# A change to a kernel

A Trainium2 kernel in Tile. Each change is traced through the code before it is run; then its result is given, and at the end why.

## The inputs

From the reference program:

~~~python
D_MODEL = 1024
BATCH = 1
SEQ = 512
DEPTH = 1
D_MIX = D_MODEL
N_MIXERS = 4
GROUP_W = D_MIX // N_MIXERS
HEAD_DIM = 64
N_HEADS_G = GROUP_W // HEAD_DIM
SSD_STATE = 128
SSD_CONV = 4
SSD_CHUNK = 128
RWKV_DECAY_LORA = 32
RWKV_A_LORA = 32
RWKV_GATE_LORA = 64
RWKV_GN_EPS = 64e-5
GLA_DK = GROUP_W // 2
GLA_HEAD_K = GLA_DK // N_HEADS_G
GLA_GATE_LORA = 16
GLA_GATE_TAU = 16.0
GLA_CHUNK = 64
MLSTM_CONV = 4
MLSTM_CHUNK = 64
N_EXPERTS = 32
TOP_K = 4
D_EXPERT = D_MODEL
SWIGLU_LIMIT = 7.0
SWIGLU_ALPHA = 1.702
EXPERT_BLOCK = 128
PLE_DIM = 256
DEEPNORM_ALPHA = (2 * DEPTH) ** 0.25
DEEPNORM_BETA = (8 * DEPTH) ** -0.25
LN_EPS = 1e-5
NORM_EPS = 1e-5
SSD_SPLITS = (GROUP_W, GROUP_W, SSD_STATE, SSD_STATE, N_HEADS_G)
RWKV_SPLITS = (GROUP_W, GROUP_W, GROUP_W, RWKV_DECAY_LORA, RWKV_A_LORA, RWKV_GATE_LORA)
GLA_SPLITS = (GLA_DK, GLA_DK, GROUP_W, GLA_GATE_LORA, GROUP_W)
MLSTM_SPLITS = (GROUP_W, GROUP_W, GROUP_W, N_HEADS_G, N_HEADS_G, GROUP_W)
~~~

The reference program's inputs, by name, type and shape:

~~~text
x: float32 [1, 512, 1024]
p: float32 [1, 1, 512, 256]
w_in: float32 [1, 1024, 3484]
w_out: float32 [1, 1024, 1024]
ln1_g: float32 [1, 1024]
ln1_b: float32 [1, 1024]
ssd_conv_w: float32 [1, 4, 512]
ssd_conv_b: float32 [1, 512]
ssd_a_log: float32 [1, 4]
ssd_dt_bias: float32 [1, 4]
ssd_d: float32 [1, 4]
ssd_norm_g: float32 [1, 256]
rwkv_mu: float32 [1, 896]
rwkv_w0: float32 [1, 256]
rwkv_w_up: float32 [1, 32, 256]
rwkv_a0: float32 [1, 256]
rwkv_a_up: float32 [1, 32, 256]
rwkv_g_up: float32 [1, 64, 256]
rwkv_k_k: float32 [1, 256]
rwkv_k_a: float32 [1, 256]
rwkv_r_k: float32 [1, 4, 64]
rwkv_ln_g: float32 [1, 256]
rwkv_ln_b: float32 [1, 256]
gla_gate_up: float32 [1, 16, 128]
gla_gate_b: float32 [1, 128]
gla_norm_g: float32 [1, 256]
mlstm_conv_w: float32 [1, 4, 512]
mlstm_conv_b: float32 [1, 512]
mlstm_i_b: float32 [1, 4]
mlstm_f_b: float32 [1, 4]
mlstm_norm_g: float32 [1, 256]
router_w: float32 [1, 1024, 32]
router_b: float32 [1, 32]
exp_w_gu: float32 [1, 32, 1024, 2048]
exp_b_gu: float32 [1, 32, 2048]
exp_w_down: float32 [1, 32, 1024, 1024]
exp_b_down: float32 [1, 32, 1024]
ple_gate_w: float32 [1, 1024, 1024]
ple_proj: float32 [1, 256, 1024]
ln2_g: float32 [1, 1024]
ln2_b: float32 [1, 1024]
~~~

## The kernel

This version passes the check below. Parts that the changes do not touch are left out, as marked.

~~~python
import math
from contextlib import ExitStack
import concourse.bass as bass
import concourse.tile as tile
from concourse import mybir
from concourse._compat import with_exitstack
F32 = mybir.dt.float32
F32R = mybir.dt.float32r
BF = mybir.dt.bfloat16
I32 = mybir.dt.int32
U32 = mybir.dt.uint32
AF = mybir.ActivationFunctionType
ALU = mybir.AluOpType
PSUM = bass.MemoryType.PSUM
# ... lines 15 to 17 left out
D = 1024
E = 32
NT = 4
KT = 8
C0 = math.exp(-0.5)
SLOTS = {"rb": 14, "xh": 8, "wr": 2, "wh": 2, "wl": 2, "zb": 4, "zc": 7, "yy": 2, "rc": 4, "rd": 6, "mc": 5, "md": 4}
BANKS = {"r": 2, "o": 1, "p": 2, "m": 3}
RING2 = 8
RING3, XG, AB = 8, 2, 2
NS = 3
BIG = 18
TURN = [0, 1] + sorted(range(2, 32), key=lambda r: (r - 1.5) / (BIG - 2) if r < BIG else (r - BIG + 0.7) / (32 - BIG))
GROUPS_OF = [NS if r < BIG else NS - 1 for r in range(32)]
OPT = {"conv": ("sx0",), "lnt": ("vv","va","aa","va"), "lov": ("zb",), "pl": (0,5,8,13,16,21), "pt": (), "em": 20, "wk": 6, "ml": 0, "hold": 0, "gm": (0,), "pe": 0, "order": "SABZDIgvLqmoM", "wm": (10,8,0), "bn": (), "ad": (), "rb": (2,0,3), "pf": {(0,1):15}, "ex": 4, "xq": 1, "aq": 1,  "ap": 2, "t1": (8,8), "pa": 1,  "op": ((2,1),(0,))}
# ... lines 32 to 34 left out
BI = {n: i for i, n in enumerate(BLOCKS)}
GROUPS = ["sz", "go", "mv", "gv", "mo"]
GI = {n: i for i, n in enumerate(GROUPS)}
PV = {}
def _pv(name, n):
    PV[name] = (sum(w for _, w in PV.values()), n)
# ... lines 41 to 43 left out
NPV = sum(w for _, w in PV.values())
@with_exitstack
def tile_hybrid_trunk(ctx: ExitStack, tc: tile.TileContext, A, out, dbg=None):
    nc = tc.nc
    v, s, g, pe, sy = nc.vector, nc.scalar, nc.gpsimd, nc.tensor, nc.sync
    const = ctx.enter_context(tc.tile_pool(name="const", bufs=1))
    dram = ctx.enter_context(tc.tile_pool(name="dram", bufs=1, space=DRAM))
# ... lines 51 to 59 left out
    x1d = dram.tile([T, D], F32, name="x1d")
    accd = dram.tile([T, D], F32, name="accd")
    ovt = dram.tile([128, E + 2], F32, name="ovt")
    ove = dram.tile([128, 1], I32, name="ove")
    R = {
# ... lines 65 to 67 left out
        "biasd": dram.tile([96, 3 * D], BF, name="biasd"),
        "sel": const.tile([96, E], BF, name="sel"),
        "iota": const.tile([128, 128], BF, name="iota"), "iotas": {NS: const.tile([128, 4, 32 * NS], BF, name="iotas")},
        "row": const.tile([128, 1], F32, name="row"), "own": const.tile([96, 1], F32, name="own"),
        "e32": const.tile([128, E], F32, name="e32"), "onb": const.tile([128, 128], BF, name="onb"), "trib": const.tile([128, 128], BF, name="trib"), "auxi": const.tile([128, NT, 2], BF, name="auxi"), "mx": const.tile([128, NT, 8], F32, name="mx"), "oh": const.tile([128, NT, 4, E], BF, name="oh"),
    }
    rbp = ctx.enter_context(tc.tile_pool(name="rbp", bufs=1, side="right"))
    with ExitStack() as mix:
        mixers(tc, nc, A, rbp, dram, mix, ctx, ident, ones, tri, x1d, accd, R, dbg)
    if dbg is not None and "acc" not in dbg:
        return
    moe(ctx, tc, nc, A, ident, rbp, R, x1d, accd, ovt, ove, out, dbg)
def _rsqrt(nc, pool, y, x, scale, eps, name):
# ... lines 81 to 83 left out
    if y.shape[-1] == 1:
# ... lines 85 to 87 left out
        for _ in range(3):
# ... lines 89 to 94 left out
    for _ in range(3):
# ... lines 96 to 98 left out
def mixers(tc, nc, A, rbp, dram, mix, ctx, ident, ones, tri, x1d, accd, R, dbg):
    v, s, g, pe, sy = nc.vector, nc.scalar, nc.gpsimd, nc.tensor, nc.sync
    mp = mix.enter_context(tc.tile_pool(name="mp", bufs=1))
    wk = mix.enter_context(tc.tile_pool(name="wk", bufs=1))
    wq = mix.enter_context(tc.tile_pool(name="wq", bufs=1))
    early = ExitStack()
    wrp = ctx.enter_context(tc.tile_pool(name="wrp", bufs=1, side="right"))
    wz = early.enter_context(tc.tile_pool(name="wz", bufs=1, side="right"))
    pg = mix.enter_context(tc.tile_pool(name="pg", bufs=1, space=PSUM))
    def tl(tag, shape, name, dtype=F32):
        return {"rb": rbp, "zb": wz, "zc": wz, "rd": wz, "wr": wrp, "yy": wq, "rc": wq, "mc": wq}.get(tag, wk).tile(shape, dtype, name=name, tag=tag, bufs=SLOTS[tag])
    def ps(tag, name):
        return pg.tile([128, 512], F32, name=name, tag=tag, bufs=BANKS[tag])
    def mm(o, l, r, start=True, stop=True, **kw):
        pe.matmul(o, l, r, start=start, stop=stop, **kw)
    def flat(t):
        return t.rearrange("p a b -> p (a b)")
    W2 = [128, 2, 512]
    def split(src, shape, name, hi="wh", lo="wl", raw="wr"):
        w = tl(raw, shape, name)
# ... lines 119 to 125 stand in the diff
    def warm(n):
        p = ps("m", "warm")
        for _ in range(n):
            mm(p, wt[:, 0:128], wt)
    wt = mp.tile([128, 512], BF, name="wt")
    v.memset(wt, 0.0)
    warm(OPT["wm"][0])
    w0 = wsplit(0)
    x2 = [split(A["xT"][:, 2 * h:2 * h + 2], W2, f"x{h}", "xh", "xh", "zb") for h in range(4)]
    xh, xl = [x[0] for x in x2], [x[1] for x in x2]
    pv = mp.tile([128, NPV], F32, name="pv")
    tv = mp.tile([128, 16], F32, name="tv")
    up = mp.tile([128, 256], F32, name="up")
    gup = mp.tile([128, 128], F32, name="gup")
    gv = mp.tile([128, 4, 256], F32, name="gv")
    for t_, n in ((pv, "pv"), (tv, "tv"), (up, "up")):
        nc.scalar.dma_start(t_, A[n])
    nc.scalar.dma_start(gup[96:112], A["gup"])
    nc.scalar.dma_start(flat(gv), A["gv"].to_broadcast([128, 1024]))
# ... lines 145 to 160 left out
    ris = tl("zb", W2, "ris")
# ... lines 162 to 165 left out
    for q in range(2):
        r = slice(64 * q, 64 * q + 64)
# ... lines 168 to 178 left out
    def proj(name):
        i = BI[name]
        wh, wl = w0 if i == 0 else wsplit(i)
        p = ps("p", "pj")
        n = 0
        for a, b in ((wh, xh), (wl, xh), (wh, xl)):
            for k in range(KT):
                if i == 0 and n in (2, 4, 6):
                    warm(OPT["wm"][1])
# ... lines 188 to 190 left out
    def projt(name):
        i = GI[name]
        w = [split(A["wT"][i, h], [128, 4, 256], "w") for h in range(2)]
        for c in range(NT):
            tk = slice(128 * c, 128 * c + 128)
            p = ps("p", "pt")
            n = 0
            for a, b in ((0, xh), (1, xh), (0, xl)):
                for k in range(KT):
                    mm(p[:, 0:256], b[k // 2][:, k % 2, tk], w[k // 4][a][:, k % 4], start=(n == 0), stop=(n == 3 * KT - 1))
# ... lines 201 to 203 left out
    def finish_tm(name, k, i, y, tag, pt="m"):
# ... lines 205 to 207 left out
        tk = slice(128 * i, 128 * i + 128)
        p = ps(pt, "yT")
# ... lines 210 to 212 left out
        s.activation(yh[:, :, tk], pp_, AF.Copy)
        R["done"] = v.tensor_sub(yl[:, :, tk], pp_, yh[:, :, tk].bitcast(F32)).ins
        if dbg is not None and name in dbg:
            sy.dma_start(dbg[name][128 * i:128 * i + 128], y)
    def rsqrt(y, x, scale, eps, name):
        _rsqrt(nc, mp, y, x, scale, eps, name)
    def shift_mix(p, i, dst):
        s.activation(dst, p, AF.Copy, scale=omu[:, i:i + 1])
        v.scalar_tensor_tensor(dst[:, 1:], p[:, :511], P("mu", i), dst[:, 1:], op0=ALU.mult, op1=ALU.add)
    HP = [(j, p, slice(64 * p, 64 * p + 64)) for j in range(2) for p in range(2)]
    def rwkv():
        lo = tl("rc", [128, 512], "lo")
# ... lines 225 to 250 left out
        ep, em, eex = tl("rb", W2, "ep"), tl("rb", W2, "em"), sgw
        s.activation(ep, cs, AF.Exp, scale=-C0 / 2)
        s.activation(em, cs, AF.Exp, scale=C0 / 2)
# ... lines 254 to 313 left out
        g.iota(iu, pattern=[[-1, 16], [1, 32]], base=0, channel_multiplier=0)
# ... lines 315 to 323 left out
        for t_, src in zip(td, (Tx, Tn)):
# ... lines 325 to 349 left out
        def turned(c):
            tk = slice(64 * c, 64 * c + 64)
            KT_, VU = tl("rd", [128, 256], "KT"), tl("rd", [128, 4, 64], "VU")
            p_ = ps("o", "kT")
            for j in range(2):
                pe.transpose(p_[:, 128 * j:128 * j + 128], KB[j][:, c].rearrange("p a b -> p (a b)"), ident)
                pe.transpose(p_[0:64, 256 + 128 * j:384 + 128 * j], rv_[:, j, tk], ident)
            s.activation(KT_, p_[:, 0:256], AF.Copy)
            s.activation(VU[0:64].rearrange("p a b -> p (a b)"), p_[0:64, 256:512], AF.Copy)
            return KT_, VU
        ahead = turned(0)
        for c in range(8):
# ... lines 362 to 367 left out
            pw = ps("r", "WO")
# ... lines 369 to 378 left out
            pu = ps("r", "U")
# ... lines 380 to 495 left out
    def wide(src, name, tag="mc"):
# ... lines 497 to 512 left out
    def ssd():
# ... lines 514 to 530 left out
        for c in range(NT):
            tk = slice(128 * c, 128 * c + 128)
# ... lines 533 to 580 left out
    def mlstm():
        mq, mk, vm = Z["mq"], Z["mk"], Z["mv"]
        csp, Gr, one, nm = (tl("rc", [128, 512], n) for n in ("csp", "Gr", "one", "nm"))
# ... lines 584 to 586 left out
        v.tensor_tensor_scan(nm, one, Gr, 0.0, op0=ALU.mult, op1=ALU.max)
# ... lines 588 to 592 left out
        for i in reversed(range(NT)):
# ... lines 594 to 634 left out
            v.tensor_reduce(rd[:, 2], h64_(y), axis=mybir.AxisListType.X, op=ALU.add)
# ... lines 636 to 638 left out
            v.tensor_reduce(rd[:, 3], h64_(sq), axis=mybir.AxisListType.X, op=ALU.add)
            rsqrt(rd[:, 4], rd[:, 3], 1.0 / 64, 1e-5, f"mr{i}")
            v.tensor_tensor(h64_(y), h64_(y), b64(rd[:, 4]), op=ALU.mult)
            (v if i in OPT["gm"] else g).tensor_mul(y, y, gv[:, 3])
            finish_tm("y_mlstm", 6, i, y, "rb", "o")
    def gla():
        vg = Z["gv"]
        la, ge, eq = Z["la"], Z["ge"], Z["eq"]
        qb = [tl("zb", [128, 2, 512], f"qb{i}") for i in range(2)]
# ... lines 648 to 650 left out
        for h in range(4):
            r = slice(32 * h, 32 * h + 32)
# ... lines 653 to 662 left out
        s.activation(flat(kdt), p, AF.Copy)
# ... lines 664 to 666 left out
        for c in range(7):
            i, cp = c // 2, c % 2
            r = slice(64 * cp, 64 * cp + 64)
# ... lines 670 to 676 left out
        for c in range(NT):
            tk = slice(128 * c, 128 * c + 128)
            p = ps("m", "ga")
            for i in range(2):
                mm(p[:, 256 * i:256 * i + 256], ki[:, tk], qb[i][:, :, tk])
            at = tl("mc", [128, 4, 128], "at")
            v.tensor_tensor(at, p.rearrange("p (h t) -> p h t", h=4), mbd[:, None].to_broadcast([128, 4, 128]),
                            op=ALU.mult)
            po = ps("m", "go")
            for h in range(4):
                mm(po[:, 64 * h:64 * h + 64], at[:, h], vg[:, c, 64 * h:64 * h + 64], start=(h == 0), stop=(h == 3),
                   skip_group_check=True)
            for cp in range(2):
                if c == 0 and cp == 0:
                    continue
                t64 = slice(128 * c + 64 * cp, 128 * c + 64 * cp + 64)
# ... lines 693 to 700 left out
            v.tensor_reduce(gr[:, 0], h64_(sq), axis=mybir.AxisListType.X, op=ALU.add)
# ... lines 702 to 705 left out
    def biases():
        it = tl("md", [128, 128], "it", I32)
        g.iota(it, pattern=[[1, 128]], base=1, channel_multiplier=0)
        v.tensor_copy(R["iota"], it)
        v.tensor_copy(R["iotas"][NS], R["iota"][:, None, 0:32 * NS].to_broadcast([128, 4, 32 * NS]))
        v.tensor_scalar(i32f, it[:, 0:E], -1.0, None, op0=ALU.add)
        g.iota(it[:, 0:1], pattern=[[1, 1]], base=0, channel_multiplier=1)
        v.tensor_copy(R["row"], it[:, 0:1])
        v.tensor_copy(trib, tri)
        v.tensor_copy(onb, ones)
        for i in range(NT):
            g.memset(R["auxi"][:, i, 0:1], 128.0 * i - EMPTY)
        g.tensor_copy(R["auxi"][:, :, 1:2], R["row"][:, :, None].to_broadcast([128, NT, 1]))
        for q in range(3):
            v.tensor_copy(R["sel"][32 * q:32 * q + 32], ident[32 * q:32 * q + 32, 32 * q:32 * q + 32])
            v.tensor_scalar(R["own"][32 * q:32 * q + 32], R["row"][32 * q:32 * q + 32], 32.0 * q, None, op0=ALU.subtract)
        v.tensor_copy(R["e32"], i32f)
        for c in range(6):
            cc = slice(512 * c, 512 * c + 512)
            b0, bb = tl("mc", [96, 512], "b0"), tl("md", [96, 512], "bb", BF)
            for q in range(3):
# ... lines 727 to 733 stand in the diff
    xt, L = [], {}
    def residual():
        for n in ("ln1_g", "ln1_b"):
            L[n] = tl("xh", [128, D], n)
            sy.dma_start(L[n], A[n].to_broadcast([128, D]))
        L["rw"] = tl("mc", [128, KT, E], "rw")
        sy.dma_start(L["rw"], A["rw"])
        L["lgt"] = tl("md", [128, NT, E], "lgt")
        L["rb"] = mp.tile([128, E], F32, name="rb")
        sy.dma_start(L["rb"], A["rb"].to_broadcast([128, E]))
        lnT = mp.tile([128, 2, KT], F32, name="lnT")
        sy.dma_start(lnT, A["lnT"])
        L["rwg"] = tl("md", [128, KT, E], "rwg")
# ... lines 747 to 753 left out
        v.tensor_add(L["rb"], L["rb"], p[:, 0:E])
        s.activation(L["rs"], p[:, E:2 * E], AF.Copy)
        for i in range(NT):
            xt.append(tl("xh", [128, D], f"xt{i}"))
            sy.dma_start(xt[i], A["xt"][:, i])
            s.activation(xt[i], xt[i], AF.Copy, scale=ALPHA)
    def mixed(p, i, kq, w, first, last):
        tk = slice(128 * i, 128 * i + 128)
        for kk in range(2):
            for y, u in ((0, 0), (1, 0), (0, 1)):
                mm(p, Y[kq][y][:, kk, tk], w[u][:, kk], start=(first and kk + y + u == 0), stop=(last and kk + u == 2))
    def added(p, i, h, total=None):
        hs = slice(512 * h, 512 * h + 512)
# ... lines 767 to 770 left out
    def wout(h, kq, *tags):
        return split(A["wO"][h, kq], [128, 2, 512], "wo", *tags)
    seq = ["rb"] * 7 + ["r2"] * RING2 + ["rb"] * (SLOTS["rb"] - 9) + ["wr"] * 2 + ["r3"] * RING3 + ["rb"] * 2
    room = {**SLOTS, "r2": RING2, "r3": RING3, "pp": NT}
    def raw(look=False):
        n = R["n"]
        if n < len(seq) + OPT["ex"]:
            tag = (seq[:-2] + ["pp"] * OPT["ex"] + seq[-2:])[n]
        else:
            tag = seq[(n - OPT["ex"]) % len(seq)]
        if look:
            return tag, R["at"].get(tag, 0) % room[tag]
        R["n"] += 1
        R["at"][tag] = R["at"].get(tag, 0) + 1
        return R["pools"][tag].tile([128, D], F32, name="w", tag=tag, bufs=room[tag])
    def ahead(n):
        for _ in range(n):
            R["taken"].append(raw(look=True))
            w = raw()
            sy.dma_start(w, A["we"][0, len(R["pre"])])
            R["pre"].append(w)
    R["pre"], R["raw"], R["n"], R["at"], R["taken"] = [], raw, 0, {}, []
    R["peek"] = lambda: raw(look=True)
    def outproj():
        for h in range(2):
            banks = {}
            for n, kqs in enumerate(((2, 1), (0,))):
                w = [wout(h, kq) for kq in kqs]
                ahead(OPT["pf"].get((n, h), 0))
                for i in reversed(range(NT)):
                    if n == 0:
                        banks[i] = ps("pr"[i % 2], "mix")
                    for kq, u in zip(kqs, w):
                        mixed(banks[i], i, kq, u, kq == 2, kq == 0 and not (h == 1 and OPT["hold"]))
                    if n == 1 and not (h == 1 and OPT["hold"]):
                        added(banks[i], i, h)
# ... lines 807 to 815 left out
    def norm1(i):
        for h in range(2):
            if h == 1 and OPT["hold"]:
                p = banks[i]
                mixed(p, i, 3, w3[h], False, True)
            else:
                p = ps("m" if OPT["hold"] else "pr"[(i + h) % 2], "mix")
                mixed(p, i, 3, w3[h], True, True)
            added(p, i, h, st[:, i, h:h + 1])
        v.tensor_scalar(ag[:, i, 0:1], st[:, i, 0:1], st[:, i, 1:2], -1.0 / D, op0=ALU.add, op1=ALU.mult)
        s.activation(mp.tile([128, D], BF, name="dev", tag="SS"), xt[i], AF.Square, bias=ag[:, i, 0:1], accum_out=ag[:, i, 1:2])
        rsqrt(rs[:, i, 0:1], ag[:, i, 1:2], 1.0 / D, 1e-5, f"ln{i}")
    def apply1(i):
        for h in range(2):
            y, hs = xt[i][:, 512 * h:512 * h + 512], slice(512 * h, 512 * h + 512)
# ... lines 831 to 847 left out
    def router(i):
        lgt, oh = L["lgt"], R["oh"]
        xT = tl("xh", [128, KT, 128], "xT")
# ... lines 851 to 859 left out
        v.scalar_tensor_tensor(lgt[:, i], lgt[:, i], rs[:, i, 0:1], L["rb"], op0=ALU.mult, op1=ALU.add)
# ... lines 861 to 864 left out
        with nc.allow_low_precision(reason="sums of one 1 and three 0"):
# ... lines 866 to 887 left out
    todo = {"S": small, "A": xs, "B": bc, "Z": lambda: group("sz", "silu"), "D": ssd, "I": biases, "g": go,
            "v": lambda: group("gv", "value"), "L": gla, "q": qk, "m": mvs, "o": lambda: group("mo", "tanh", "rb"),
            "M": mlstm}
    for c in OPT["order"]:
        todo[c]()
    early.close()
    R["bp"] = ctx.enter_context(tc.tile_pool(name="bp", bufs=1, side="right"))
    R["bias"] = R["bp"].tile([96, 3 * D], BF, name="bias")
    R["ring2"] = ctx.enter_context(tc.tile_pool(name="ring2", bufs=RING2, side="right"))
    R["pools"] = {"rb": rbp, "wr": wrp, "r2": R["ring2"]}
    if late:
# ... lines 899 to 901 left out
        ahead(OPT["pf"].get(3, 0))
        sy.dma_start(R["bias"], R["biasd"])
    if not late:
        return
    for i in reversed(range(NT)):
        norm1(i)
        if OPT["ap"] == 1 and i < NT - 1:
            apply1(i + 1)
        router(i)
        if OPT["ap"] == 0:
            apply1(i)
    for i in {0: (), 1: (0,), 2: (3, 2, 1, 0), 3: (0, 3, 2, 1)}[OPT["ap"]]:
        apply1(i)
    if OPT["aq"] >= 2:
        with tc.issue_after(L["x", 0]):
            for i in reversed(range(OPT["aq"] - 2, NT)):
                s.dma_start(accd[128 * i:128 * i + 128], xt[i])
    ranked(nc, R, ps("r", "rank"), mskb)
def ranked(nc, R, p, mskb, order=lambda m: m):
# ... lines 921 to 930 left out
def moe(ctx, tc, nc, A, ident, rbp, R, x1d, accd, ovt, ove, out, dbg):
    v, s, g, pe, sy = nc.vector, nc.scalar, nc.gpsimd, nc.tensor, nc.sync
    ring2, bias = R["ring2"], R["bias"]
    xp = ctx.enter_context(tc.tile_pool(name="xp", bufs=1))
    xg = [xp.tile([128, D], F32, name=f"xg{i}", tag=f"xg{i}") for i in range(XG)]
    g.memset(xg[0], 0.0)
    ep = ctx.enter_context(tc.tile_pool(name="ep", bufs=1))
    hp = ctx.enter_context(tc.tile_pool(name="hp", bufs=1))
    dp = ctx.enter_context(tc.tile_pool(name="dp", bufs=2))
    R["pools"]["r3"] = ctx.enter_context(tc.tile_pool(name="ring3", bufs=RING3))
    tp = ctx.enter_context(tc.tile_pool(name="tp", bufs=1))
    R["pools"]["pp"] = tp
    ppt = []
    pp = ctx.enter_context(tc.tile_pool(name="pp", bufs=1, space=PSUM))
    def bank(tag, name):
        return pp.tile([128, 512], F32, name=name, tag=tag, bufs={"tr": 2, "gu": 3, "dn": 3}[tag])
    accq = accd.rearrange("t (c n) -> (t c) n", c=4)
    ixt = ep.tile([96, E], I32, name="ixt")
    ixs = ep.tile([128, E, NS], I32, name="ixs")
    gate = ep.tile([128, E, NS], F32, name="gate")
# ... lines 951 to 953 left out
    def onehots(e, pool):
        n = GROUPS_OF[e]
        pt = pool.tile([128, NT, 128 * NS], BF, name="pt")
        for i in range(NT):
            v.tensor_scalar(pt[:, i, 0:128 * n], R["iotas"][n].rearrange("p c t -> p (c t)"),
                            R["rankm"][:, i, e:e + 1], None, op0=ALU.is_equal)
        return pt
    def picked(e, pt, rhs, n, tokens, quarters):
        p = bank("tr", "tr")
        ns, m = GROUPS_OF[e], None
        if quarters:
            for s_ in range(ns):
                for i in range(NT):
                    m = ordered(pe.matmul(p[:, 8 * s_:8 * s_ + n], pt[:, i, s_:128 * ns:ns], rhs(i), start=(s_ == 0 and i == 0),
                                          stop=(s_ == ns - 1 and i == NT - 1), skip_group_check=True))
        x = None
        if tokens:
            for i in range(NT):
                m = ordered(pe.matmul(p[0:32 * ns, 32:34], pt[:, i, 0:32 * ns], rhs(i)[:, 0:2], start=(not quarters and i == 0),
                                      stop=(i == NT - 1), skip_group_check=True))
            t = dp.tile([96, 1], F32, name="tokn")
            v.tensor_scalar(t[0:32 * ns], p[0:32 * ns, 33:34], EMPTY, None, op0=ALU.add)
            x = v.tensor_tensor(ixt[0:32 * ns, e:e + 1], p[0:32 * ns, 32:33], t[0:32 * ns], op=ALU.add)
        if quarters:
            d = dp.tile([128, NS, 5], F32, name="d")
            v.tensor_copy(d[:, 0:ns, 0:n], p[:, 0:8 * ns].rearrange("p (a b) -> p a b", b=8)[:, :, 0:n])
            t = dp.tile([128, NS], F32, name="tok")
            v.tensor_add(t[:, 0:ns], d[:, 0:ns, 0], d[:, 0:ns, 1])
            v.tensor_scalar(ixs[:, e, 0:ns], t[:, 0:ns], 4.0, off, op0=ALU.mult, op1=ALU.add)
            t = dp.tile([128, NS], F32, name="gsum")
            v.tensor_add(t[:, 0:ns], d[:, 0:ns, 2], d[:, 0:ns, 3])
# ... lines 985 to 990 stand in the diff
        return m
    def first():
        m, x = picked(0, onehots(0, dp), lambda i: R["auxi"][:, i], 2, True, False)
        return m.ins, x.ins, load(0)
    eid, eii = ep.tile([128, E], F32, name="eid"), ep.tile([128, E], I32, name="eii")
    sel2, marks = ep.tile([96, E], BF, name="sel2"), ep.tile([128, NT, E], BF, name="marks")
    def listed():
        n = 32 * (NS - 1)
        R["iotas"][NS - 1] = ep.tile([128, 4, n], BF, name="iotas2")
        g.tensor_copy(R["iotas"][NS - 1], R["iota"][:, None, 0:n].to_broadcast([128, 4, n]))
        e32, add = R["e32"], dict(axis=mybir.AxisListType.X, op=ALU.add)
        row = lambda t: t[:, None].to_broadcast([128, E, E])
        col = lambda t: t[:, :, None].to_broadcast([128, E, E])
# ... lines 1004 to 1008 left out
        big = lambda: dp.tile([128, E, E], BF, name="big", bufs=1)
# ... lines 1010 to 1012 left out
        oh = R["oh"].rearrange("p i a e -> p (i a) e")
        t = big()[:, 0:4 * NT]
        v.tensor_tensor(t, oh, pos[:, None].to_broadcast([128, 4 * NT, E]), op=ALU.mult)
# ... lines 1016 to 1018 left out
        with nc.allow_low_precision(reason="sums of one 1 and three 0"):
# ... lines 1020 to 1026 left out
    def gates():
        mx, oh = R["mx"], R["oh2"]
# ... lines 1029 to 1031 left out
        v.tensor_reduce(gs, gt, axis=mybir.AxisListType.X, op=ALU.add)
        v.reciprocal(gs, gs)
        v.scalar_tensor_tensor(gt, gt, 1.0 / ALPHA, gs[:, :, None].to_broadcast([128, NT, 4]), op0=ALU.mult, op1=ALU.mult)
        og = dp.tile([128, NT, 4, E], F32, name="big", bufs=1)
        v.tensor_tensor(og, oh, gt[:, :, :, None].to_broadcast([128, NT, 4, E]), op=ALU.mult)
        gw = ep.tile([128, NT, E], F32, name="gw")
        v.tensor_reduce(gw, og.rearrange("p t a e -> p t e a"), axis=mybir.AxisListType.X, op=ALU.add)
# ... lines 1039 to 1044 left out
    def dispatch(e):
        picked(e, onehots(e, dp), lambda i: R["aux"][:, i, e], 5, e > 0, True)
    def load(e):
        n = 32 * GROUPS_OF[e]
        return g.indirect_dma_start(out=xg[TURN.index(e) % XG][0:n], out_offset=None, in_=x1d,
                                    in_offset=bass.IndirectOffsetOnAxis(ap=ixt[0:n, e:e + 1], axis=0),
                                    bounds_check=T - 1, oob_is_err=False).ins
    ring, kept, waits, place = [], {}, {}, {}
    def unit(tag_of, src):
        if R["pre"]:
            ring.append(R["pre"].pop(0))
# ... lines 1056 to 1059 left out
            return False
        w = R["raw"]()
        if isinstance(src, tuple):
            j, u = src
            if j not in place:
                place[j] = nc.values_load(eii[0:1, TURN[j]:TURN[j] + 1], engines=[mybir.EngineType.SP], min_val=0, max_val=E - 1)
            sy.dma_start(w[:, None], A["we"][bass.ds(place[j], 1), u].rearrange("o p n -> p o n"))
        else:
            sy.dma_start(w, src)
        waits[tag, n] = len(ring)
        ring.append(w)
        return True
    srcs = []
    for e in range(E):
# ... lines 1074 to 1079 stand in the diff
        waits[tag, n] = i
    def pump():
        while len(ring) < len(srcs) and unit(None, srcs[len(ring)]):
            pass
    for i in range(len(srcs)):
        kept[i] = False
    def used(i):
        kept[i] = True
        pump()
    def turned(sources, name):
        p = bank("tr", "tr")
        out = []
        for n, src in enumerate(sources):
            for j in range(2):
                ordered(pe.transpose(p[:, 256 * n + 128 * j:256 * n + 128 * j + 128], src[:, 128 * j:128 * j + 128], ident))
        for n, nm in enumerate(name):
            t = hp.tile([128, 2, 128], F32, name=nm, tag="h", bufs=2 * NS)
            s.activation(t.rearrange("p a b -> p (a b)"), p[:, 256 * n:256 * n + 256], AF.Copy)
            out.append(t)
        return out
    def tokens(j):
        n = 32 * GROUPS_OF[TURN[j]]
        t = hp.tile([128, KT, 96], F32, name="x", tag="x", bufs=2)
        for h in range(2):
            p = bank("tr", "tr")
            for k in range(4):
                c = 512 * h + 128 * k
                ordered(pe.transpose(p[:, n * k:n * k + n], xg[j % XG][0:n, c:c + 128], ident[0:n, 0:n]))
            s.activation(t[:, 4 * h:4 * h + 4, 0:n], p[:, 0:4 * n].rearrange("p (k n) -> p k n", k=4), AF.Copy)
        return t
    def opened(e, tag, o, w):
        p = bank(tag, tag)
        sel = (R["sel"] if e < 2 else sel2)[:, TURN[e]:TURN[e] + 1].to_broadcast([96, 32])
        for c in range(4):
            with tc.issue_after(mm0) if e == 0 else ExitStack():
                ordered(pe.matmul(p[32 * c:32 * c + 32, 0:w], sel, bias[:, o + w * c:o + w * c + w], start=True, stop=False,
                                  tile_position=(0, 32 * c)))
        return p
    def up(p, e, xT, g_, ks, last):
        for k in ks:
            for c in range(4):
                w = ring[base(e) + 2 * k + c // 2][:, 512 * (c % 2):512 * (c % 2) + 512]
                ordered(pe.matmul(p[32 * c:32 * c + 32], xT[:, k, g_:32 * GROUPS_OF[TURN[e]]:GROUPS_OF[TURN[e]]], w,
                                  start=False, stop=(k == KT - 1), tile_position=(0, 32 * c)))
            if last:
                used(base(e) + 2 * k)
                used(base(e) + 2 * k + 1)
    def down(p, e, hT, ks, last):
        m = None
        for k in ks:
            for c in range(4):
                w = ring[base(e) + 16 + k][:, 256 * c:256 * c + 256]
                m = ordered(pe.matmul(p[32 * c:32 * c + 32, 0:256], hT[:, k % 2, 32 * (k // 2):32 * (k // 2) + 32], w,
                                      start=False, stop=(k == KT - 1), tile_position=(0, 32 * c)))
            if last:
# ... lines 1135 to 1141 stand in the diff
        v.scalar_tensor_tensor(b, b, 1.0, a, op0=ALU.add, op1=ALU.mult)
        v.tensor_mul(b, b, c)
        return b
    def put(e, s_, p):
# ... lines 1146 to 1168 stand in the diff
        v.memset(cap[:, 0:BIG], 32.0 * NS)
        v.memset(cap[:, BIG:E], 32.0 * NS - 32)
        v.tensor_sub(over, R["cnt"], cap)
        for b in range(4):
            v.tensor_scalar(fl[:, b], over, 128.0 * b, None, op0=ALU.is_gt)
        f2 = lambda t: t.rearrange("p a b -> p (a b)")
        on = ep.tile([128, 4 * E], F32, name="oon")
        v.memset(on, 1.0)
        v.tensor_tensor_scan(f2(pos), on, f2(fl), 0.0, op0=ALU.mult, op1=ALU.add)
        tot = ep.tile([128, 1], I32, name="otot")
        v.tensor_copy(tot, pos[:, 3, E - 1:E])
        v.tensor_scalar(pos, pos, R["row"], -1.0, op0=ALU.subtract, op1=ALU.add)
        v.scalar_tensor_tensor(M, pos, 0.0, fl, op0=ALU.is_equal, op1=ALU.mult)
        tab = ep.tile([128, E + 2], F32, name="otab")
# ... lines 1183 to 1187 left out
        v.tensor_reduce(tab[:, E:E + 1], f2(M), axis=mybir.AxisListType.X, op=ALU.add)
        idx = M[:, 0]
        v.tensor_mul(idx, eid, tab[:, 0:E])
        v.tensor_reduce(tab[:, E + 1:E + 2], idx, axis=mybir.AxisListType.X, op=ALU.add)
        ei = ep.tile([128, 1], I32, name="oei")
        v.tensor_copy(ei, tab[:, E + 1:E + 2])
        sy.dma_start(ovt, tab)
        sy.dma_start(ove, ei)
        row = ep.tile([1, 128], I32, name="orow")
        sy.dma_start(row, ove.rearrange("p o -> o p"))
        return tot, row
    def overflow(then):
        with tc.tile_pool(name="ov", bufs=1) as ov:
            n = nc.values_load(tot[0:1, 0:1], min_val=0, max_val=24)
            with tc.For_i(0, n, 1) as j:
                e = nc.values_load(row[0:1, bass.ds(j, 1)], engines=[mybir.EngineType.SP], min_val=0, max_val=E - 1)
                tab = ov.tile([128, E + 2], F32, name="tab")
                sy.dma_start(tab, ovt[bass.ds(j, 1)].to_broadcast([128, E + 2]))
# ... lines 1206 to 1209 left out
                v.tensor_reduce(rk[:, :, 0], w32, axis=mybir.AxisListType.X, op=ALU.add)
                v.tensor_scalar(rk[:, :, 0], rk[:, :, 0], tab[:, E:E + 1], None, op0=ALU.subtract)
                for q in range(3):
                    v.tensor_tensor(w32, R["aux"][:, :, :, 2 + q], oneh, op=ALU.mult)
                    v.tensor_reduce(rk[:, :, 1 + q], w32, axis=mybir.AxisListType.X, op=ALU.add)
# ... lines 1215 to 1217 left out
                pt = ov.tile([128, NT, 128], BF, name="pt")
                p = bank("tr", "tr")
                for i in range(NT):
                    v.tensor_scalar(pt[:, i], R["iota"], rk[:, i, 0:1], None, op0=ALU.is_equal)
                    pe.matmul(p[:, 0:5], pt[:, i], ax[:, i], start=(i == 0), stop=(i == NT - 1))
# ... lines 1223 to 1228 left out
                def big(name):
                    return ring2.tile([128, D], F32, name=name, tag="r2", bufs=RING2)
                x = big("x")
                g.memset(x, 0.0)
                g.indirect_dma_start(out=x, out_offset=None, in_=x1d,
                                     in_offset=bass.IndirectOffsetOnAxis(ap=gi_, axis=0),
                                     bounds_check=T - 1, oob_is_err=False)
                def turn_(src, n, name):
                    t = big(name).rearrange("p (k t) -> p k t", t=128)
                    for h in range(n // 4):
                        p = bank("tr", "tr")
                        for k in range(4):
                            pe.transpose(p[:, 128 * k:128 * k + 128], src[:, 512 * h + 128 * k:512 * h + 128 * k + 128],
# ... lines 1242 to 1244 left out
                def product(ps, xT, units, view, o):
                    for k in range(KT):
                        wt = big("wt")
                        sy.dma_start(wt[:, None], A["we"][bass.ds(e, 1), units[k]].rearrange("o p n -> p o n"))
                        for i in range(2):
                            pe.matmul(ps[i], xT[:, k], view(wt, i), start=(k == 0), stop=(k == KT - 1))
                    bb = big("bb")
                    sy.dma_start(bb, A["bias"][bass.ds(e, 1), o:o + D].to_broadcast([128, D]))
                    for i in range(2):
                        t = view(bb, i)
                        v.tensor_add(t, t, ps[i].rearrange("p (c n) -> p c n", n=256))
                    return bb
                gl_ = lambda t, i: t.rearrange("p (c g n) -> p c g n", c=2, g=2)[:, :, i]
                dn_ = lambda t, i: t.rearrange("p (i c n) -> p i c n", i=2, c=2)[:, i]
                xT = turn_(x, KT, "xT")
                act = big("act")
                for h in range(2):
                    ps = [bank("gu", f"gu{i}") for i in range(2)]
                    gl = product(ps, xT, range(h, 16, 2), gl_, D * h)
# ... lines 1264 to 1270 left out
                hT = turn_(act, KT, "hT")
                ps = [bank("dn", f"dn{i}") for i in range(2)]
                y = product(ps, hT, range(16, 24), dn_, 2 * D)
                v.tensor_scalar(y, y, d[:, 3:4], None, op0=ALU.mult)
                g.indirect_dma_start(out=accd, out_offset=bass.IndirectOffsetOnAxis(ap=gi_, axis=0),
                                     in_=y, in_offset=None, compute_op=ALU.add, bounds_check=T - 1, oob_is_err=False)
                then()
    mm0, ix0, ld0 = first()
    pump()
    state["pin"] = True
    xT = tokens(0)
    with tc.issue_after(ix0), tc.issue_after(ld0):
        g.dma_start(accd, x1d)
        for t in xg[1:]:
            g.memset(t, 0.0)
        listed()
    for j in range(E):
# ... lines 1288 to 1309 stand in the diff
                dispatch(r_)
# ... lines 1311 to 1350 stand in the diff
        for h in range(2):
            p = bank("tr", "tr")
            for k in range(4):
                pe.transpose(p[:, 128 * k:128 * k + 128], src[:, 512 * h + 128 * k:512 * h + 128 * k + 128], ident)
            p = p.rearrange("p (k t) -> p k t", t=128)
            s.activation(hi[:, 4 * h:4 * h + 4], p, AF.Copy, scale=ALPHA)
# ... lines 1357 to 1365 stand in the diff
        hs = []
        for i in range(NT):
            hs.append(ring2.tile([128, D], F32, name=f"h{i}", tag="r2", bufs=RING2))
            for n in (slice(0, 512), slice(512, D)):
                hl = sy.dma_start(hs[i][:, n], accd[128 * i:128 * i + 128, n]).ins
            if dbg is not None and "acc" in dbg:
                sy.dma_start(dbg["acc"][128 * i:128 * i + 128], hs[i])
        if not l2:
            l2.extend(xp.tile([128, D], F32, name=n, tag=f"xg{i}") for i, n in enumerate(("l2g", "l2b")))
            for t_, n in zip(l2, ("ln2_g", "ln2_b")):
                with tc.issue_after(hl):
                    sy.dma_start(t_, A[n].to_broadcast([128, D]))
        for i in range(NT):
            hT = transposed(hs[i])
            cuts = [slice(0, 512), slice(512, D)] if i < NT - 1 else [slice(0, 512), slice(512, 768), slice(768, D)]
            st = tl.tile([128, 3, 6], F32, name="st", bufs=2)
            q = None
            for h, n in enumerate(cuts):
                w = n.stop - n.start
                p = bank("gu", "gu")[:, :w]
                with tc.issue_after(q) if i and h else ExitStack():
                    for k in range(KT):
                        (xh, xl), (wh, wl) = [t[:, k] for t in hT], [t[:, n] for t in wg[k]]
                        pe.matmul(p, xh, wh, start=(k == 0), stop=False)
                        pe.matmul(p, xl, wh, start=False, stop=False)
                        q = pe.matmul(p, xh, wl, start=False, stop=(k == KT - 1)).ins
                a = dp.tile([128, 512], F32, name="sg", tag="gs"[h % 2] + "t", bufs=1)[:, :w]
                s.activation(a, p, AF.Sigmoid)
                v.tensor_mul(a, a, ppt[i][:, n])
                v.scalar_tensor_tensor(hs[i][:, n], hs[i][:, n], ALPHA, a, op0=ALU.mult, op1=ALU.add)
                v.bn_stats(st[:, h], hs[i][:, n])
            ag = tl.tile([128, 4], F32, name="ag", bufs=2)
            v.bn_aggr(ag[:, 0:2], st[:, 0:len(cuts)].rearrange("p a b -> p (a b)"))
            _rsqrt(nc, tl, ag[:, 2:3], ag[:, 1:2], 1.0, 1e-5, f"ln2{i}")
            for h in range(2):
                n = slice(512 * h, 512 * h + 512)
                v.scalar_tensor_tensor(hs[i][:, n], hs[i][:, n], ag[:, 0:1], l2[0][:, n], op0=ALU.subtract, op1=ALU.mult)
                v.scalar_tensor_tensor(hs[i][:, n], hs[i][:, n], ag[:, 2:3], l2[1][:, n], op0=ALU.mult, op1=ALU.add)
                sy.dma_start(out[0, 128 * i:128 * i + 128, n], hs[i][:, n])
# ... lines 1405 to 1412 left out
def _lay_out(inp, experts=True):
# ... lines 1414 to 1417 left out
    r["xT"] = x.T.reshape(KT, 128, T).transpose(1, 0, 2)
    r["xt"] = x.reshape(NT, 128, D).transpose(1, 0, 2)
# ... lines 1420 to 1427 left out
    small = np.zeros((D, 128), w.dtype)
# ... lines 1429 to 1449 left out
    r["up"] = np.concatenate([a["rwkv_w_up"][0], a["rwkv_a_up"][0], a["rwkv_g_up"][0]], 0)
# ... lines 1451 to 1453 left out
    for o, n in (("rb", "router_b"), ("ln1_g", "ln1_g"), ("ln1_b", "ln1_b"), ("ln2_g", "ln2_g"), ("ln2_b", "ln2_b")):
        r[o] = a[n]
    r["lnT"] = np.stack([a[n][0].reshape(KT, 128).T for n in ("ln1_g", "ln1_b")], 1)
    bg = a["exp_b_gu"][0].reshape(E, 2, 4, 256).transpose(0, 2, 1, 3).reshape(E, 2 * D)
    r["bias"] = np.concatenate([bg, a["exp_b_down"][0]], 1)
    if experts:
        gu = a["exp_w_gu"][0].reshape(E, KT, 128, 2, 2, 2, 256).transpose(0, 1, 4, 2, 5, 3, 6).reshape(E, 16, 128, D)
        r["we"] = np.concatenate([gu, a["exp_w_down"][0].reshape(E, KT, 128, D)], 1)
    r["pT"] = a["p"][0, 0].T.reshape(2, 128, T).transpose(1, 0, 2).reshape(128, 2 * T)
    r["pproj"] = a["ple_proj"][0].reshape(2, 128, D)
    r["pgw"] = a["ple_gate_w"][0].reshape(KT, 128, D)
    return {k: np.ascontiguousarray(v) for k, v in r.items()}
def kernel(**inputs):
# ... lines 1467 to 1472 left out
    arrays, A = {}, {}
    for name, a in _lay_out({n: inputs[n] for n in _INS}).items():
        arrays[f"in_{name}_dram"] = a
        A[name] = nc.dram_tensor(f"in_{name}_dram", a.shape, _mybir.dt.from_np(a.dtype), kind="ExternalInput").ap()
    outs = []
    for i, (shape, dtype) in enumerate(_OUTS):
        dt = _mybir.dt.from_np(_np.dtype(dtype))
        outs.append(nc.dram_tensor(f"out_{i}_dram", shape, dt, kind="ExternalOutput").ap())
# ... lines 1481 to 1484 left out
~~~

## The check

Each version is built for the chip and then run in the instruction-level simulator with its race detector on. The run must end, and the outputs must be finite and agree with the reference within bounds. A version can fail by a data race, a semaphore race, a deadlock, NaN or inf, wrong values, a read of memory that it has not written, or a refusal by the build. The simulator fills memory that was never written with NaN and refuses most reads of bytes that still belong to an earlier tile. Tile gives a tile its slot at its first write; tiles of one tag take their slots in the order in which the code first writes them, while other ready work may be reordered; a deadlock over slots is found when the kernel is built.

## Change 1, to the kernel above

~~~diff
--- before.py
+++ after.py
@@ -119,7 +119,7 @@
         sy.dma_start(w, src)
         wh, wl = tl(hi, shape, name + "h", F32R), tl(lo, shape, name + "l", F32R)
         s.activation(wh, w, AF.Copy)
-        (v if (raw if raw == "zb" else name[:2]) in OPT["lov"] else g).tensor_sub(wl, w, wh.bitcast(F32))
+        v.tensor_sub(wl, w, wh.bitcast(F32))
         return wh, wl
     def wsplit(i):
         return split(A["wA"][i], [128, KT, 128], "w")
@@ -727,7 +727,7 @@
                 sy.dma_start(b0[32 * q:32 * q + 32], A["bias"][:, cc])
             s.activation(bb, b0, AF.Copy)
             for n in (64, 32):
-                g.tensor_sub(b0[0:n], b0[0:n], bb[0:n])
+                v.tensor_sub(b0[0:n], b0[0:n], bb[0:n])
                 s.activation(bb[0:n], b0[0:n], AF.Copy)
             sy.dma_start(R["biasd"][:, cc], bb)
     late = dbg is None or "x1" in dbg or "acc" in dbg
@@ -985,6 +985,15 @@
             v.tensor_add(gate[:, e, 0:ns], t[:, 0:ns], d[:, 0:ns, 4])
         return m, x
     state = {"pin": False}
+    wg = []
+    def gateweights():
+        for k in range(KT):
+            w = ring[len(srcs) - KT + k]
+            pool, tag, n = [(R["pools"]["r3"], "r3", RING3), (R["pools"]["wr"], "wr", SLOTS["wr"])][k] if k < 2 else (rbp, "rb", SLOTS["rb"])
+            hi, lo = (pool.tile([128, D], F32R, name=x, tag=tag, bufs=n) for x in ("wh", "wl"))
+            s.activation(hi, w, AF.Copy)
+            v.tensor_sub(lo, w, hi.bitcast(F32))
+            wg.append((hi, lo))
     def ordered(m):
         if state["pin"]:
             tc.keep_in_program_order(m)
@@ -1074,6 +1083,7 @@
         if e == OPT["em"]:
             srcs += [A["pT"], A["pproj"][0], A["pproj"][1]]
         srcs += [A["we"][e, u] if e < 2 else (e, u) for u in range(24)]
+    srcs += [A["pgw"][k] for k in range(KT)]
     base = lambda e: 24 * e + (3 if e >= OPT["em"] else 0)
     npre = len(R["pre"])
     for i, (tag, n) in enumerate(R["taken"]):
@@ -1135,7 +1145,7 @@
                 used(base(e) + 16 + k)
         return m
     def swiglu(p):
-        a, b, c = (dp.tile([128, 256], F32, name=n, tag=n, bufs=AB) for n in "abc")
+        a, b, c = (dp.tile([128, 256], F32, name=n, tag=n, bufs={"a": AB, "b": NS, "c": 1}[n]) for n in "abc")
         v.tensor_scalar(a, p[:, 0:256], 7.0, None, op0=ALU.min)
         s.activation(c, a, AF.Sigmoid, scale=1.702)
         v.tensor_scalar(b, p[:, 256:512], 7.0, -7.0, op0=ALU.min, op1=ALU.max)
@@ -1146,23 +1156,30 @@
         y = dp.tile([128, 256], F32, name="y", bufs=4)
         r = TURN[e]
         last = s.activation(y, p[:, 0:256], AF.Copy, scale=gate[:, r, s_:s_ + 1]).ins
-        return last, g.indirect_dma_start(out=accq, out_offset=bass.IndirectOffsetOnAxis(ap=ixs[:, r, s_:s_ + 1], axis=0),
+        x = g.indirect_dma_start(out=accq, out_offset=bass.IndirectOffsetOnAxis(ap=ixs[:, r, s_:s_ + 1], axis=0),
                                           in_=y, in_offset=None, compute_op=ALU.add, bounds_check=4 * T - 1,
                                           oob_is_err=False).ins
-    def embed():
+        for o in added if s_ else ():
+            tc.declare_no_dep(x, o, reason="groups of one expert's slots hold different tokens, so they add to different rows")
+        if not s_:
+            added.clear()
+        added.append(x)
+        return last
+    added = []
+    def embed(i, tag):
         at = base(OPT["em"]) - 3
         pT, *pw = ring[at:at + 3]
-        for i in range(NT):
-            ppt.append(tp.tile([128, D], F32, name=f"pp{i}", tag="pp", bufs=NT))
-            tk = slice(128 * i, 128 * i + 128)
-            for h in range(2):
-                p = bank("gu", "emb")
-                n = slice(512 * h, 512 * h + 512)
-                for k in range(2):
-                    ordered(pe.matmul(p, pT[:, 512 * k:512 * k + 512][:, tk], pw[k][:, n], start=(k == 0), stop=(k == 1)))
-                s.activation(ppt[i][:, n], p, AF.Copy)
-        for i in range(3):
-            used(at + i)
+        ppt.append(tp.tile([128, D], F32, name=f"pp{i}", tag="pp", bufs=NT))
+        tk = slice(128 * i, 128 * i + 128)
+        for h in range(2):
+            p = bank(tag, "emb")
+            n = slice(512 * h, 512 * h + 512)
+            for k in range(2):
+                ordered(pe.matmul(p, pT[:, 512 * k:512 * k + 512][:, tk], pw[k][:, n], start=(k == 0), stop=(k == 1)))
+            s.activation(ppt[i][:, n], p, AF.Copy)
+        if i == NT - 1:
+            for i in range(3):
+                used(at + i)
     def blocks():
         fl, pos, M = (ep.tile([128, 4, E], F32, name=n) for n in ("ofl", "opos", "oM"))
         cap, over = (ep.tile([128, E], F32, name=n) for n in ("ocap", "over"))
@@ -1288,22 +1305,20 @@
         r, more = TURN[j], j + 1 < E
         ns = GROUPS_OF[r]
         act, hT, nxt = [], [], None
-        def upper(g_):
-            pu = opened(j, "gu", 0, 512)
-            last = g_ == ns - 1
-            if last:
-                up(pu, j, xT, g_, range(4), True)
-                hT.extend(turned(act, ["h"] * len(act)))
-                up(pu, j, xT, g_, range(4, KT), True)
-            else:
-                up(pu, j, xT, g_, range(KT), False)
-            act.append(swiglu(pu))
+        if j and more:
+            load(TURN[j + 1])
+        if j == OPT["em"]:
+            embed(0, "dn")
+        pu = [opened(j, "gu", 0, 512) for _ in range(ns)]
+        for k in range(KT - 2):
+            for g_ in range(ns):
+                up(pu[g_], j, xT, g_, [k], g_ == ns - 1)
+            if j == OPT["em"] and k == 3:
+                embed(1, "dn")
+        for g_ in range(ns):
+            up(pu[g_], j, xT, g_, range(KT - 2, KT), g_ == ns - 1)
+            act.append(swiglu(pu[g_]))
         if j == 0:
-            pu = [opened(j, "gu", 0, 512) for _ in range(ns)]
-            for k in range(KT):
-                for g_ in range(ns):
-                    up(pu[g_], j, xT, g_, [k], g_ == ns - 1)
-            act += [swiglu(p) for p in pu]
             ranked(nc, R, bank("tr", "tr"), marks, ordered)
             gates()
             for r_ in TURN[:3]:
@@ -1311,40 +1326,29 @@
                 if r_ == TURN[1]:
                     load(r_)
             tot, row = blocks()
-            hT.extend(turned(act[:-1], ["h"] * (ns - 1)))
-        else:
-            upper(0)
-            if ns > 2:
-                upper(1)
-            if j + 2 < E:
-                dispatch(TURN[j + 2])
-            if more:
-                load(TURN[j + 1])
-            upper(ns - 1)
+        elif j + 2 < E:
+            dispatch(TURN[j + 2])
         if j == OPT["em"]:
-            embed()
+            embed(2, "dn")
+        hT.extend(turned(act[:ns - 1], ["h"] * (ns - 1)))
+        if more and j:
+            nxt = tokens(j + 1)
+        hT.extend(turned(act[ns - 1:], ["h"]))
+        pd = []
         for g_ in range(ns):
-            pd = opened(j, "dn", 2048, 256)
-            if g_ == ns - 2:
-                down(pd, j, hT[g_], range(5), False)
-                hT += turned(act[-1:], ["h"])
-                if more:
-                    nxt = tokens(j + 1)
-                down(pd, j, hT[g_], range(5, KT), False)
-            else:
-                down(pd, j, hT[g_], range(KT), g_ == ns - 1)
-            last, put_ = put(j, g_, pd)
+            pd.append(opened(j, "dn", 2048, 256))
+            down(pd[g_], j, hT[g_], range(3), g_ == ns - 1)
+        for k in range(3, KT):
+            for g_ in range(ns):
+                down(pd[g_], j, hT[g_], [k], g_ == ns - 1)
+        if j == OPT["em"]:
+            embed(3, "gu")
+        if more and not j:
+            nxt = tokens(j + 1)
+        for g_ in range(ns):
+            last = put(j, g_, pd[g_])
         xT = nxt
     state["pin"] = False
-    turn = [0]
-    def weights(src, pools, q=sy):
-        turn[0] += 1
-        w = ring2.tile([128, D], F32, name="w", tag="r2", bufs=RING2)
-        q.dma_start(w, src)
-        hi, lo = (pools[i][0].tile([128, D], F32R, name=x, tag=pools[i][1], bufs=pools[i][2]) for i, x in enumerate(("wh", "wl")))
-        s.activation(hi, w, AF.Copy)
-        (g if turn[0] % 8 in OPT['pt'] else v).tensor_sub(lo, w, hi.bitcast(F32))
-        return hi, lo
     r3 = R["pools"]["r3"]
     def transposed(src):
         hi, lo = (r3.tile([128, KT, 128], F32R, name="h" + x, tag="r3", bufs=RING3) for x in "hl")
@@ -1357,9 +1361,11 @@
             v.scalar_tensor_tensor(lo[:, 4 * h:4 * h + 4], p, ALPHA, hi[:, 4 * h:4 * h + 4].bitcast(F32), op0=ALU.mult,
                                    op1=ALU.subtract)
         return hi, lo
-    with tc.issue_after(last), tc.issue_after(put_):
-        wg = [weights(A["pgw"][k], ((rbp, "rb", SLOTS["rb"]),) * 2 if k < SLOTS["rb"] // 2 else ((r3, "r3", RING3),) * 2,
-                      q=sy if k < OPT["wk"] else g) for k in range(KT)]
+    with tc.issue_after(last):
+        gateweights()
+    p = bank("gu", "warm")
+    for _ in range(32):
+        tc.keep_in_program_order(pe.matmul(p, R["iota"], R["oh"].rearrange("p i a e -> p (i a e)"), start=True, stop=True))
     tl = ctx.enter_context(tc.tile_pool(name="tl", bufs=1))
     l2 = []
     def finish():
~~~

### Trace

1. Hunks in order.
- H1: `wl` in `split` always on `v`.
- H2: the `b0` subtraction moves from `g` to `v`.
- H3: new `gateweights`: reads `ring[len(srcs)-8+k]`, takes hi/lo from "r3" (k=0), "wr" (k=1), "rb" (k=2..7).
- H4: eight `pgw` units join `srcs`, 771 to 779 entries.
- H5: `swiglu` bufs a=2, b=3, c=1.
- H6: `put` drops edges between scatter-adds into `accq` within one expert; `embed(i, tag)` per token tile.
- H7: all `ns` "gu" banks open at once; `load` moves to the top of the trip.
- H8: all `ns` "dn" banks open at once; `tokens`, `embed`, `put` move.
- H9: `weights` removed; 32 warm matmuls into a "gu" bank.

2. H1, H2. Operands are SBUF, starting at partition 0, so both inputs share a quadrant. The F32R output of `v.tensor_sub(wl, ...)` has the same form as `lo` in the removed `weights`. In H2, `bb` is written by `s.activation(bb, b0, AF.Copy)` before the read. SBUF in H5: a+b+c was 2+2+2 KiB, is 2+3+1 KiB.

3. Slots "b" and "h". `swiglu` returns `b`; `act` holds at most `ns`=3 and bufs is 3. `c` is released by `v.tensor_mul(b, b, c)`; the next sigmoid waits only for that. "h" has 6 slots, 3 used per expert. No cycle here.

4. `xg`. `load(e)` writes `xg[TURN.index(e) % 2]`. In trip j≥1, `load(TURN[j+1])` writes `xg[(j+1)%2]`, last read by `tokens(j-1)` in trip j-2. Are its indices `ixt[:, TURN[j+1]]` written? For j=1, TURN[2] is dispatched in trip 0 (`TURN[:3]`); for j≥2, by `dispatch(TURN[j + 2])` of trip j-1, with tokens true for e>0. For j=30, TURN[31] came in trip 29 (31 < 32). `tokens(1)` in trip 0 follows `load(r_)`. Tag "x" has 2 slots: `xT` and `nxt`.

5. PSUM "gu", 3 banks. With ns=3 three banks open; each is released by the two `tensor_scalar` reads in `swiglu` of the same trip. The next trip's `opened` follows those on the PE. Group g finishes k=6,7 before group ns-1 calls `used`, so every unit's readers are traced before `pump` gives the slot away. For k=0..5 `last` is true only for the final group as well.

6. PSUM "dn", 3 banks. Trip j: `pd[0..ns-1]`, released by the activation in `put`. Each tile has its own bank, `start=True` comes only from `opened`, per quadrant `32*c`, and `down` accumulates with `start=False`; interleaving over k touches different banks. `used(base+16+k)` for k=0..2 fires in the first loop at g=ns-1, after all groups have read those units.

7. `embed` at j=20. ns is 2 or 3. `embed(0,"dn")` takes two "dn" tiles; the earlier holders `pd` of trip 19 are released by `put` activations, which need only earlier work. Each embed tile is released by `s.activation(ppt[i][:, n], p, AF.Copy)`. `embed(3,"gu")` comes after all `swiglu` reads, and avoids "dn", which `pd` holds until `put`. Had it used "dn" with ns=3 it would wait for `put`'s activations; the tag argument avoids that.

8. Ring at j=20. `at` = 483-3 = 480. Units 480..482 are now read at the top of the trip and kept until `embed(3)`. They precede expert 20's units (483..506) in `srcs`, so they are loaded first. Three slots stay held while 24 units pass. The ring has 7+8+5+2+8+2 = 32 slots (plus 4 "pp" in the first lap), and 27 < 32. Does `seq` come round to the slots of 480..482 before they are used? That is unit 512, in expert 21 (507..530), needed only after `embed(3)` calls `used`. `unit` returns False meanwhile, and `pump` resumes at `used(at+i)`. The four "pp" slots held units from the first lap (n=30..33), used by expert 1, so `ppt` finds them free.

9. Tags of the tail. For n ≥ 36 the tag is `seq[(n-4) % 32]`, and n equals the ring index if every unit comes from `raw`. Gate units 771..778 give 767..774 mod 32 = 31, 0..6. `seq[31]` and `seq[0..6]` are all "rb": eight raw gate tiles in "rb". The last `used` calls free enough: unit 778 replaces unit 746 (expert 30), so `ring[778]` exists before `gateweights`.

10. Do hi/lo fit? "rb" has 14 slots; raw gate tiles take 8, leaving 6 as expert 31 frees its units (747..770 have indices 743..766 mod 32 = 7..30, so "rb" holds 5+1 = 6 of them). k=0: hi, lo in "r3", raw 0 is released. k=1: both "wr" slots, raw 1 released. Free "rb" = 6+2 = 8. Each of k=2..7 takes 2 and returns 1: before k=2 8 free, k=3 7, k=4 6, k=5 5, k=6 4, k=7 3; after it 2. With slots from a free pool the count never falls short. If slots went strictly round, allocation order is E×6, R0..R7, then 12 new tiles: the first six replace E, the next replace R0, R1 (k=5), R2, R3 (k=6), R4, R5 (k=7), each released by an earlier k. No cycle either way. "r3": 8 slots, 2 kept, `transposed` takes 2 per tile, released after each tile's matmuls; previously k=7 also held 2.

11. Removed waits. `issue_after(put_)` ordered only the removed weight DMAs; those DMAs now come through `unit`, into tiles that Tile tracks. "r2" is no longer used by gate weights; after the expert loop only `overflow` and `finish` take tiles from it.

12. `declare_no_dep`. For s_=0 `added` is cleared and the edge to the previous expert's scatters stays. For s_=1,2 edges to the same expert's earlier groups go. Do rows coincide? `ixs` = 4·token + `off`, slots taken as `s_:128*ns:ns`, each rank matching one token, so groups hold different tokens. Empty slots carry the EMPTY offset and rest on `bounds_check=4*T-1, oob_is_err=False`; the lines for `off` and `aux` are left out. The Trainium skill, DMA: Bandwidth & Descriptors, states that accumulating DMAs lose data only on the same bytes.

13. Cross-expert order. Does scatter (j, 1) wait for expert j-1's scatters once its edge to (j, 0) is gone? Scatter (j,0) waits at issue on the GpSimd queue, and (j,1) issues later from that queue if order is kept. Whether (j+1, 0) gets edges to all three unordered writers, or only the last, depends on the builder's access history; the printed lines do not show it. A token may sit in (j,0) and (j+1,0). The `y` tile has 4 slots, which gives partial ordering only. This stays a possible race, not a shown one.

14. Warm matmuls. `R["iota"]` [128,128] bf16 is written in `biases`; `R["oh"]` flattens to 4·4·32 = 512 columns, one bank, written in `router` and read by `listed`. Each has start and stop; nothing reads the bank.

15. No fault certain on every schedule appears. The slot counts of steps 8 and 10 close. The riskiest access is the unordered scatter-add into `accq`, closed for one expert by distinct tokens per slot and by `for o in added if s_ else ()` keeping the first group's edges; a race report there is the leading alternative, a slot deadlock at build the next. The forecast is a pass.

Verdict before the run: it passes the check (chance of passing: 62 in 100).

### Result

The version failed with a data race.

~~~text
RaceCondition: Single-core race (core 0)
READ(accd_68) without proper synchronization with prior op WRITE(accd_68) that updates DMASW0_49 to 64, but this READ only waited on DMASW0_49 >= 48. Both are SDMA packets (numbered per (queue, engine) ring, over the whole run, in the order their producers registered them): prior is packet #24 on SWDGE queue 0 (qPoolDynamic) engine 6; current is packet #26 on SWDGE queue 0 (qPoolDynamic) engine 5: different SDMA engines of one queue, and nothing but a waited semaphore orders packets across engines. Remedy: wait the earlier DMA's semaphore before issuing the later one, or keep every packet of o [cut]
Prior Instruction I-6153 :  PL DMACopy wait:S[DMASW0_49]>=48 out=[dt.float32@accd_68_set:[[256, 2048], [1, 256]]] in=[dt.float32@y_6149_set:[[256, 128], [1, 256]], dt.int32@ixs_3832_set+57:[[96, 128], [1, 1]], R[Pool_val_2047_6151]] queue=qPoolDynamic mode=Copy oob_is_err=False cce_op=AluOpType.add single_packet=False ant_dge_precooked=False  update:S[DMASW0_49]+=16
Current Instruction I-6530 :  PL DMACopy wait:S[Activation_49]>=346 out=[dt.float32@accd_68_set:[[256, 2048], [1, 256]]] in=[dt.float32@y_6526_set:[[256, 128], [1, 256]], dt.int32@ixs_3832_set+12:[[96, 128], [1, 1]], R[Pool_val_2047_6528]] queue=qPoolDynamic mode=Copy oob_is_err=False cce_op=AluOpType.add single_packet=False ant_dge_precooked=False  update:S[DMASW2_49]+=16
~~~

## Trying a fix

Step 13 found this. Offset 57 = 3·19+0 and 12 = 3·4+0: (TURN[5], 0), prior I-6153, and (TURN[6], 0), current I-6530. With (TURN[5], 1)'s edge dropped, I-6530 lacks DMASW0_49>=64. Dropping `declare_no_dep` restores the chain. The remedy's end is cut.

~~~diff
--- before.py
+++ after.py
@@ -1160,11 +1160,5 @@
                                           in_=y, in_offset=None, compute_op=ALU.add, bounds_check=4 * T - 1,
                                           oob_is_err=False).ins
-        for o in added if s_ else ():
-            tc.declare_no_dep(x, o, reason="groups of one expert's slots hold different tokens, so they add to different rows")
-        if not s_:
-            added.clear()
-        added.append(x)
         return last
-    added = []
     def embed(i, tag):
         at = base(OPT["em"]) - 3
~~~

Every scatter into `accq` again waits for the scatter before it, inside an expert and across experts, so completion of the last one covers all earlier ones, also for `overflow` and `finish`. The four `y` slots wait only on earlier scatters, so no slot cycle is expected. The run stopped at the seventh trip, so `embed`, `gateweights` and the warm matmuls have yet to run to the end; a fault hidden there is the main risk. Chance of passing: 85 in 100.

The patched version passed the check.

The run confirms that the race goes once each add into `accq` waits for its predecessor, and that the rest of change 1, `gateweights` and the warm matmuls included, passes with that chain; no chip ran the patched version. The patch cures the fault but orders more than needed: adds of one expert's groups, which hold different tokens, wait again, so the overlap that H6 set out to allow is given up. The restored chain also reaches the loads in `finish`, so no other place is left to mend.

## Why change 1 failed

The rule is in the message and in the Trainium skill, DMA: Bandwidth & Descriptors, which agree: a waited completion semaphore orders a DMA's read after an earlier DMA's write of the same bytes, and a shared queue does not. Before the change every add waited for its predecessor, and that unbroken chain covered all earlier adds. A chip could be harmed: an accumulating DMA reads, then writes, so a token routed to both experts can lose an addition.

The trace in hindsight. Step 13 asked the right question and ended with "This stays a possible race, not a shown one"; step 15 counted the access as closed for one expert "by `for o in added if s_ else ()` keeping the first group's edges". That line keeps only the edge the builder draws; step 12, with "the edge to the previous expert's scatters stays", and the forecast in step 15 assumed unchecked that it covers all of the previous expert's adds; the message shows that it did not cover (TURN[5], 0), so both steps are false there. The printed lines do not show what the builder draws, but they do show that no line of the kernel itself supplies the missing order: `added.clear()` only empties the list used for the declarations. The slots of `y` in step 13 do not help here: `bufs=4`, and these two adds stand two apart. No step checked the same gap for `hl` in `finish`; the failing run stopped before it, and the patched version closes it with the same chain. Step 10's "5+1 = 6" is right. The slot deadlock named as an alternative did not arise, and the patched version keeps those lines.

To carry over. Where a change declares accumulating DMAs to one buffer independent of each other, list every later access that may touch the same bytes and find, for each of those DMAs and not only the last, what shows it complete, such as a waited completion: its own, or that of a DMA which itself waited for it. Issue order on one queue does not count.
